# A change to a kernel

A Trainium2 kernel in Tile. Each change is traced through the code before it is run; then its result is given, and at the end why.

## The inputs

From the reference program:

~~~python
D_MODEL = 1024
BATCH = 1
SEQ = 512
DEPTH = 2
N_A = DEPTH // 2
N_B = DEPTH - N_A
MEM_LEN = 256
MEM_HEADS = 4
MEM_DH = D_MODEL // (2 * MEM_HEADS)
MEM_WIDTH = MEM_HEADS * MEM_DH
GLA_HEADS = 4
GLA_DV = D_MODEL // (2 * GLA_HEADS)
GLA_DK = GLA_DV // 2
GLA_QK = GLA_HEADS * GLA_DK
GLA_V = GLA_HEADS * GLA_DV
GLA_RANK = 16
GLA_TAU = 16.0
GLA_CHUNK = 64
NSA_HEADS = 8
NSA_GROUPS = 2
NSA_HPG = NSA_HEADS // NSA_GROUPS
NSA_DH = D_MODEL // (2 * NSA_HEADS)
NSA_WIDTH = NSA_HEADS * NSA_DH
KV_WIDTH = NSA_GROUPS * NSA_DH
CMP_BLOCK = 32
CMP_STRIDE = 16
CMP_HIDDEN = 256
SEL_BLOCK = 64
SEL_TOPN = 16
WINDOW = 512
Q_BLOCK = 128
FFN_DIM = ((8 * D_MODEL // 3 + 127) // 128) * 128
CONV_WIDTH = 3
EPS = 1e-6
A_PROJ = 2 * GLA_QK + 2 * GLA_V + GLA_RANK + MEM_WIDTH
B_PROJ = NSA_WIDTH + 3 * NSA_HEADS + MEM_WIDTH
SHARED_KV_PROJ = 6 * KV_WIDTH
F32 = jnp.float32
DEPTH_2 = 1
D_MIX = D_MODEL
SC_WIDTH = D_MIX // 4
SC_GROUPS = 4
SC_KERNEL = 3
GDN_WIDTH = D_MIX // 2
def setup_inputs(seed=0):
    out = dict(first_inputs(seed))
    for name, value in second_inputs(seed + 1).items():
        if name != "x":
            out[name + "_2"] = value
    return out
def setup_inputs(seed=0):
    import zlib
    import numpy as np
    out = dict(_drawn_inputs(seed))
    spreads = {}
    factors = {'g_mem': 8.0,
     'conv_b': 6.011,
     'a_b_alpha': 8.0,
     'a_g_head': 4.194,
     'g_kv': 8.0,
     'pe_k': 8.0,
     'w_norm_mix_2': 2.681,
     'w_gdn_norm_2': 28.567,
     'w_norm_ffn_2': 12.223,
     'w_norm_final_2': 7.743,
     'g_ffn': 3.217,
     'pe_v': 8.0}
    for name, (base, spread) in spreads.items():
        noise = np.random.default_rng([zlib.crc32(name.encode()), seed]).standard_normal(out[name].shape)
        drawn = base * np.exp(spread * noise) if base else spread * noise
        out[name] = __import__('jax').numpy.asarray(drawn.astype(out[name].dtype))
    for name, factor in factors.items():
        out[name] = (out[name] * factor).astype(out[name].dtype)
    return out
~~~

## The kernel

This version passes the check below. Parts that the changes do not touch are left out, as marked.

~~~python
import math
from contextlib import contextmanager
import numpy as np
import concourse.bacc as bacc
import concourse.bass as bass
import concourse.tile as tile
from concourse import mybir
from concourse.bass_utils import run_bass_kernel_spmd
F32 = mybir.dt.float32
F32R = mybir.dt.float32r
AF = mybir.ActivationFunctionType
ALU = mybir.AluOpType
AX = mybir.AxisListType
PSUM = bass.MemoryType.PSUM
P = 128
T = 512
D = 1024
KC = 8
FF = 2816
NJ = FF // P
EPS = 1e-6
CHUNKS = ((0, 6), (6, 12), (12, 17), (17, 22))
NEG = -1.0e30
def unit_list():
    u = []
    full = tuple(range(KC))
    def f(key, src, l, cols):
        u.append((key, src, l, full, cols, P))
    def t(key, src, l, cols):
        u.append((key + (0,), src, l, (0, 1, 2, 3), cols, len(cols)))
        u.append((key + (1,), src, l, (4, 5, 6, 7), cols, len(cols)))
# ... lines 32 to 83 left out
def unit_map():
    m, off = {}, 0
    for key, src, l, kcs, cols, width in unit_list():
        m[key] = (off, len(kcs), width)
        off += P * len(kcs) * width
    return m, off
VEC = (("gmix", 16), ("gffn", 16), ("gmem", 16), ("gkv", 8), ("gfin", 8), ("wn2", 8), ("wf2", 8),
       ("wfin2", 8), ("cw", 132), ("cb", 44), ("fc2", 132), ("sconv", 6), ("gconv", 48),
       ("ghead", 1), ("gdnn", 1), ("pek", 16), ("pev", 16), ("alog", 16), ("dtb", 16))
CST = (("ident", 128), ("masks", 1024), ("tri", 128), ("strict", 128), ("nlow", 128),
       ("nones", 128), ("negm", 128))
CPH = (("mlev", 1152), ("alibi", 512), ("cdist", 128), ("qsc", 4))
SMALL = (("walpha", 256), ("wck2", 128), ("wcv2", 128))
def offsets(spec):
    m, o = {}, 0
    for n, w in spec:
        m[n] = (o, w)
        o += w
    return m, o
def constants():
# ... lines 104 to 106 left out
    masks = np.zeros((P, 8, P))
    mlev = np.zeros((P, 9, P))
    for l in range(7):
        h = 64 >> l
        blk, up = i // (2 * h), (i // h) % 2
        masks[:, l] = (blk[:, None] == blk[None, :]) & (up[:, None] == 0) & (up[None, :] == 1)
        mid = blk * 2 * h + h
        a = i[:, None]
        hi = (a >= mid[None, :]) & (a <= i[None, :]) & (up[None, :] == 1)
        lo = (a > i[None, :]) & (a < mid[None, :]) & (up[None, :] == 0)
        mlev[:, l] = (hi | lo) / 16.0
    masks[:, 7] = np.eye(P)
    mlev[:, 7] = (i[:, None] <= i[None, :]) / 16.0
    mlev[:, 8] = (i[:, None] > i[None, :]) / 16.0
    c["masks"], c["mlev"] = masks.reshape(P, -1), mlev.reshape(P, -1)
    c["tri"] = i[:, None] <= i[None, :]
    c["strict"] = i[:, None] < i[None, :]
# ... lines 124 to 134 left out
    c["qsc"] = 0.125 * 2.0 ** (np.arange(4)[None, :] + 4 * (i[:, None] >= 64) + 1.0)
    cat = lambda spec: np.concatenate([np.asarray(c[n], np.float32).reshape(P, w) for n, w in spec], axis=1)
    return cat(CST), cat(CPH)
def layout(inp):
# ... lines 139 to 142 left out
    wp = np.zeros(total, np.float32)
    for key, src, l, kcs, cols, width in unit_list():
        w = x[src] if l is None else x[src][l]
        off = m[key][0]
        v = wp[off:off + P * len(kcs) * width].reshape(P, len(kcs), width)
        v[:, :, :len(cols)] = w.reshape(-1, P, w.shape[-1])[list(kcs)][:, :, cols].transpose(1, 0, 2)
    col = lambda a: np.asarray(a, np.float32).reshape(-1, P).T
    rep = lambda a: np.broadcast_to(np.tile(np.asarray(a, np.float32).reshape(-1), 4)[None, :], (P, 16))
    pe = lambda a: a.reshape(16, P).T
    vec = {"gmix": col(x["g_mix"]), "gffn": col(x["g_ffn"]), "gmem": col(x["g_mem"]), "gkv": col(x["g_kv"]),
# ... lines 153 to 156 left out
           "pev": pe(x["pe_v"]), "alog": rep(x["gdn_a_log_2"]), "dtb": rep(x["gdn_dt_bias_2"])}
    vec = np.concatenate([vec[n].reshape(P, w) for n, w in VEC], axis=1)
    wal = np.zeros((P, 256), np.float32)
    wal[:16] = x["a_w_alpha"][0]
    wal[16] = x["a_b_alpha"][0]
    w2 = lambda a: a.reshape(2, P, 64).transpose(1, 0, 2).reshape(P, P)
    small = np.concatenate([wal, w2(x["w_ck2"]), w2(x["w_cv2"])], axis=1)
    ck = lambda a: a.reshape(4, 4, P, 256).transpose(0, 2, 1, 3).reshape(4, P, 1024)
    wc1 = np.stack([ck(x["w_ck1"]), ck(x["w_cv1"])])
# ... lines 166 to 169 left out
    return {k: np.ascontiguousarray(v, dtype=np.float32) for k, v in out.items()}
class Net:
    def __init__(self, tc, ins, out):
        self.tc, self.nc, self.ins, self.out = tc, tc.nc, ins, out
        nc = self.nc
        self.V, self.A, self.G, self.PE = nc.vector, nc.scalar, nc.gpsimd, nc.tensor
        self.umap = unit_map()[0]
        self.voff, self.nv = offsets(VEC)
        self.coff, self.ncst = offsets(CST)
        self.n = 0
        self.flip = 0
        pool = lambda name, bufs, **k: tc.tile_pool(name=name, bufs=bufs, **k)
        self.pools = (pool("keep", 1), pool("wpool", 3), pool("xr", 16), pool("tiny", 6))
        self.stag, self.ptag = "s", "aux"
    def __enter__(self):
        self.keep, self.wpool, self.xr, self.tiny = [p.__enter__() for p in self.pools]
        return self
    def __exit__(self, *a):
        for p in reversed(self.pools):
            p.__exit__(*a)
    @contextmanager
    def phase(self, name, sbuf, psum):
        self.sbufs, self.pbufs = sbuf, psum
        with self.tc.tile_pool(name=name + "_s", bufs=1, reuse_waits="tile") as self.scr, \
                self.tc.tile_pool(name=name + "_p", bufs=1, space=PSUM, reuse_waits="tile") as self.ps:
            yield
    @contextmanager
    def stream(self, stag, ptag):
        old = self.stag, self.ptag
        self.stag, self.ptag = stag, ptag
        yield
        self.stag, self.ptag = old
    def on(self, stag, ptag, gen):
        it = iter(gen)
        while True:
            with self.stream(stag, ptag):
                try:
                    next(it)
                except StopIteration as e:
                    return e.value
            yield
    def name(self, s):
        self.n += 1
        return f"{s}{self.n}"
    def s(self, shape=(P, T), tag=None, bufs=None):
        tag = tag or self.stag
        return self.scr.tile(list(shape), F32, tag=tag, name=self.name(tag), bufs=bufs or self.sbufs[tag])
    def r(self, shape=(P, T), tag=None, bufs=None):
        return self.s(shape, tag, bufs).bitcast(F32R)
    def xsplit(self, src, gain):
        h = self.xr.tile([P, T], F32R, tag="xr", name=self.name("xh"))
        l = self.xr.tile([P, T], F32R, tag="xr", name=self.name("xl"))
        return self.split(src, gain, pair=(h, l))
    def t(self, shape, tag="t", bufs=None):
        tag = self.stag + tag
        return self.tiny.tile(list(shape), F32, tag=tag, name=self.name(tag), bufs=bufs)
    def p(self, shape=(P, T), tag=None):
        tag = tag or self.ptag
        return self.ps.tile(list(shape), F32, tag=tag, name=self.name(tag), bufs=self.pbufs[tag])
    def mm(self):
        return self.p(tag="mm")
    def v(self, name, i=0, n=1):
        o = self.voff[name][0] + i
        return self.vec[:, o:o + n]
    def c(self, name):
        o, w = self.coff[name]
        return self.cst[:, o:o + w]
    def phase_const(self, name):
        o, w = offsets(CPH)[0][name]
        t = self.s((P, w), "c_" + name, 1)
        self.nc.sync.dma_start(out=t, in_=self.ins["cph"][:, o:o + w])
        return t
    def setup(self):
        nc, sync = self.nc, self.nc.sync
        self.x = [self.keep.tile([P, T], F32, name=f"x{k}") for k in range(KC)]
        self.vec = self.keep.tile([P, self.nv], F32, name="vec")
        self.small = self.keep.tile([P, 512], F32, name="small")
        self.cst = self.keep.tile([P, self.ncst], F32, name="cst")
        sync.dma_start(out=self.vec, in_=self.ins["vec"])
        for k in range(KC):
            (sync if k % 2 else nc.scalar).dma_start(out=self.x[k], in_=self.ins["xT"][k])
        self.A.dma_start(out=self.cst, in_=self.ins["cst"])
        self.A.dma_start(out=self.small, in_=self.ins["small"])
        self.ident = self.c("ident")
        self.masks = self.c("masks").rearrange("p (l t) -> p l t", l=8)
        self.ones = self.keep.tile([P, 1], F32, name="ones")
        self.G.memset(self.ones, 1.0)
    def weights(self, *key):
        off, nk, width = self.umap[key]
        n = nk * width
        raw = self.wpool.tile([P, 1024], F32, tag="raw", name=self.name("raw"), bufs=4)
        hi = self.wpool.tile([P, 1024], F32R, tag="whi", name=self.name("whi"), bufs=3)
        lo = self.wpool.tile([P, 1024], F32R, tag="wlo", name=self.name("wlo"), bufs=3)
        self.nc.sync.dma_start(out=raw[:, :n], in_=self.ins["wp"][off:off + P * n].rearrange("(p n) -> p n", p=P))
        self.A.activation(out=hi[:, :n], in_=raw[:, :n], func=AF.Copy)
        self.V.tensor_tensor(out=lo[:, :n], in0=raw[:, :n], in1=hi[:, :n].bitcast(F32), op=ALU.subtract)
        view = lambda t: t[:, :n].rearrange("p (k w) -> p k w", k=nk)
        return view(hi), view(lo)
    def acc3(self, out, wh, wl, xh, xl, first, last):
        mm = self.PE.matmul
        mm(out=out, lhsT=wh, rhs=xh, start=first, stop=False)
        mm(out=out, lhsT=wh, rhs=xl, start=False, stop=False)
        mm(out=out, lhsT=wl, rhs=xh, start=False, stop=last)
    def proj(self, key, xs, n=T):
        wh, wl = self.weights(*key)
        ps = self.mm()
        nk = wh.shape[1]
        for k in range(nk):
            self.acc3(ps[:, :n], wh[:, k], wl[:, k], xs[k][0], xs[k][1], k == 0, k == nk - 1)
        return ps
    def proj_tok(self, key, xs, nt):
        ps = [self.p((P, 2, 256), tag="mm") for _ in range(nt // 2)]
# ... lines 282 to 295 left out
    def split(self, src, gain=None, n=T, lo_eng=None, pair=None):
        h, l = pair or (self.r()[:, :n], self.r()[:, :n])
        if gain is None:
            self.A.activation(out=h, in_=src, func=AF.Copy)
            (lo_eng or self.V).tensor_tensor(out=l, in0=src, in1=h.bitcast(F32), op=ALU.subtract)
        else:
            self.A.activation(out=h, in_=src, func=AF.Copy, scale=gain)
            self.V.scalar_tensor_tensor(out=l, in0=src, scalar=gain, in1=h.bitcast(F32), op0=ALU.mult,
                                        op1=ALU.subtract)
        return h, l
    def table(self):
        self.tc.keep_in_program_order(self.nc.scalar.preload_act_table_set("natural_log_exp_and_others"))
    def sigmoid(self, out, src):
        self.A.activation(out=out, in_=src, func=AF.Abs)
        self.A.activation(out=out, in_=out, func=AF.Exp, scale=-1.0)
        self.A.activation(out=out, in_=out, func=AF.Ln, bias=1.0)
        self.V.scalar_tensor_tensor(out=out, in0=src, scalar=0.0, in1=out, op0=ALU.min, op1=ALU.subtract)
        self.A.activation(out=out, in_=out, func=AF.Exp)
    def silu(self, x, eng=None):
        g = self.s(x.shape)
        self.sigmoid(g, x)
        (eng or self.V).tensor_tensor(out=x, in0=x, in1=g, op=ALU.mult)
    def rsqrt(self, src, shape, scale, eps):
        v, y, w = self.t(shape, "rs_v"), self.t(shape, "rs_y"), self.t(shape, "rs_w")
        self.V.tensor_scalar(out=v, in0=src, scalar1=scale, scalar2=eps, op0=ALU.mult, op1=ALU.add)
        self.A.activation(out=w, in_=v, func=AF.Ln)
        self.A.activation(out=y, in_=w, func=AF.Exp, scale=-0.5)
        self.V.tensor_tensor(out=w, in0=y, in1=y, op=ALU.mult)
        self.V.tensor_tensor(out=w, in0=w, in1=v, op=ALU.mult)
        self.V.tensor_scalar(out=w, in0=w, scalar1=-0.5, scalar2=1.5, op0=ALU.mult, op1=ALU.add)
        o = self.t(shape, "rs_o", bufs=8)
        self.V.tensor_tensor(out=o, in0=y, in1=w, op=ALU.mult)
        return o
    def bcast(self, cols, ps=None):
        ps = self.p() if ps is None else ps
        for t, c in enumerate(cols):
            self.PE.transpose(ps[:, t * P:(t + 1) * P], c.to_broadcast([P, P]), self.ident)
        return ps
    def square_sum(self, tiles, scales=None, n=T, adds=None):
        acc = None
# ... lines 336 to 347 left out
    def col_sum(self, acc, n=T):
        ps = self.p()
        for t in range(n // P):
            self.PE.matmul(out=ps[:, t:t + 1], lhsT=acc[:, t * P:(t + 1) * P], rhs=self.ones, start=True, stop=True)
        return ps[:, :n // P]
    def rstd(self, acc, n=T):
        return self.rsqrt(self.col_sum(acc, n), [P, n // P], 1.0 / D, EPS)
    def spread(self, rs, n=T):
        ps = self.bcast([rs[:, t:t + 1] for t in range(n // P)])
        R = self.s()[:, :n]
        self.V.tensor_copy(R, ps[:, :n])
        return R
    def row_rstd(self, sqs, scale, eps):
        n = len(sqs)
        ps = self.p()
        for i, q in enumerate(sqs):
            for t in range(4):
                self.PE.matmul(out=ps[:, t * n + i:t * n + i + 1], lhsT=q[:, t * P:(t + 1) * P], rhs=self.ones,
                               start=True, stop=True)
        return self.rsqrt(ps[:, :4 * n], [P, 4 * n], scale, eps)
    def stack(self, src, g, n=T):
        a, b = slice(64 * g, 64 * g + 64), slice(64 - 64 * g, 128 - 64 * g)
        o = self.r()[:, :n]
        self.A.activation(out=o[a], in_=src[a], func=AF.Copy)
        self.V.tensor_tensor(out=o[b], in0=src[a], in1=o[a].bitcast(F32), op=ALU.subtract)
        return o
    def twice(self, src, g, h, l):
        a, b = slice(64 * g, 64 * g + 64), slice(64 - 64 * g, 128 - 64 * g)
        self.A.activation(out=h[a], in_=src[a], func=AF.Copy)
        self.V.tensor_tensor(out=l[a], in0=src[a], in1=h[a].bitcast(F32), op=ALU.subtract)
        self.A.activation(out=h[b], in_=src[a], func=AF.Copy)
        self.V.tensor_copy(l[b], l[a].bitcast(F32))
    def mem_kv(self, l):
        M = 256
        xs = []
        acc = None
# ... lines 384 to 402 left out
        if l == 0:
            self.G.tensor_tensor(out=acc[:, :M], in0=acc[:, :M], in1=acc[:, M:], op=ALU.add)
            self.mem_rs = self.keep.tile([P, 2], F32, name="mem_rs")
            self.V.tensor_copy(self.mem_rs, self.rstd(acc, M))
            self.mem_R = self.keep.tile([P, M], F32, name="mem_R")
# ... lines 408 to 423 left out
    def mem_head(self, h, q, mk, mv):
        M = 256
        kT = mk[h // 2][:, h % 2]
        pt = [self.s(), self.s()]
        for half in range(2):
            ps = self.p((P, 2, M))
            mx, sm = self.t([P, 2], "mx"), self.t([P, 2], "sm")
            for i in range(2):
                t = 2 * half + i
                self.PE.matmul(out=ps[:, i], lhsT=q[:, t * P:(t + 1) * P], rhs=kT, start=True, stop=True)
            self.V.tensor_reduce(out=mx, in_=ps, axis=AX.X, op=ALU.max, negate=True)
            e = self.s((P, 2, M))
            for i in range(2):
# ... lines 437 to 446 left out
            for m in range(2):
                self.V.tensor_copy(pt[m][:, half * M:(half + 1) * M], pp[:, m])
        po = self.p()
        for m in range(2):
            self.PE.matmul(out=po, lhsT=mv[m][:, h * P:(h + 1) * P], rhs=pt[m], start=m == 0, stop=m == 1)
        return self.split(po)
    def mem_attend(self, l, name, xs, R):
        mk, mv = yield from self.mem_kv(l)
        out = []
        for h in range(4):
            ps = self.proj((name, h), xs)
            q = self.s()
            self.V.scalar_tensor_tensor(out=q, in0=ps, scalar=P ** -0.5, in1=R, op0=ALU.mult, op1=ALU.mult)
            yield
            out.append(self.mem_head(h, q, mk, mv))
            yield
        return out
    def gla(self, xs, R, rs):
        V, A, G, PE = self.V, self.A, self.G, self.PE
        ident = self.ident
        ps = self.proj(("galr",), xs)
        alr = self.s()[:32]
        G.memset(alr, 1.0)
        V.tensor_tensor(out=alr[:16], in0=ps[:16], in1=R[:16], op=ALU.mult)
        q, k = [], []
        for i in range(2):
            ps = self.proj(("gq", i), xs)
            q.append(self.s())
            V.scalar_tensor_tensor(out=q[i], in0=ps, scalar=0.125, in1=R, op0=ALU.mult, op1=ALU.mult)
            ps = self.proj(("gk", i), xs)
            k.append(self.s())
            V.tensor_tensor(out=k[i], in0=ps, in1=R, op=ALU.mult)
        la = []
        wal = self.small[:17, 0:256]
        for half in range(2):
# ... lines 482 to 490 left out
            h, lo = self.r((P, 2, 256)), self.r((P, 2, 256))
            A.activation(out=h, in_=e, func=AF.Copy)
            V.tensor_tensor(out=lo, in0=e, in1=h.bitcast(F32), op=ALU.subtract)
            la += [(h[:, i], lo[:, i]) for i in range(2)]
        ml = self.s((P, 9, P), "E").rearrange("p l t -> p (l t)")
        o, w = offsets(CPH)[0]["mlev"]
        self.nc.sync.dma_start(out=ml, in_=self.ins["cph"][:, o:o + w])
        mlev = self.scr.tile([P, 1152], F32R, tag="mlev", name="mlev", bufs=1)
        V.tensor_copy(mlev, ml)
        v = [self.s() for _ in range(4)]
        for i in range(2):
            pss = self.proj_tok(("gv", i), xs, 4)
            for t in range(4):
                A.activation(out=v[t][:, i * 256:(i + 1) * 256], in_=pss[t // 2][:, t % 2], func=AF.Copy,
                             scale=rs[:, t:t + 1])
        yield
        outs, rss = [], []
        for p in range(2):
            S = None
            po = [self.p(tag="acc") for _ in range(2)]
            for t in range(4):
                tok = slice(t * P, (t + 1) * P)
                E = self.s((P, 9, P), "E")
                el = self.t([P, 1], "el")
                for g in range(3):
                    ps = self.p((P, 3, P))
                    rhs = mlev[:, g * 384:(g + 1) * 384]
                    sl = slice(p * P, (p + 1) * P)
                    PE.matmul(out=ps, lhsT=la[t][0][:, sl], rhs=rhs, start=True, stop=False)
                    PE.matmul(out=ps, lhsT=la[t][1][:, sl], rhs=rhs, start=False, stop=True)
                    A.activation(out=E[:, 3 * g:3 * g + 3], in_=ps, func=AF.Exp)
                V.tensor_copy(el, E[:, 7, P - 1:])
                for l in range(7):
                    h = 64 >> l
                    f = lambda ap: ap.rearrange("p (b u h) -> p b u h", u=2, h=h)
                    e = f(E[:, l])
                    V.tensor_tensor(out=e[:, :, 1], in0=e[:, :, 1], in1=f(q[p][:, tok])[:, :, 1], op=ALU.mult)
                    G.tensor_tensor(out=e[:, :, 0], in0=e[:, :, 0], in1=f(k[p][:, tok])[:, :, 0], op=ALU.mult)
                V.tensor_tensor(out=E[:, 7], in0=E[:, 7], in1=q[p][:, tok], op=ALU.mult)
                V.tensor_tensor(out=E[:, 8], in0=E[:, 8], in1=k[p][:, tok], op=ALU.mult)
                for hh in range(2):
                    rows = slice(64 * hh, 64 * hh + 64)
                    hd = 2 * p + hh
                    am = self.s((P, 8, P), "am")
                    for g in range(2):
                        ps = self.p((P, 4, P))
                        for l in range(4):
                            lv = 4 * g + l
                            a, b = (E[rows, lv],) * 2 if lv < 7 else (k[p][rows, tok], q[p][rows, tok])
                            PE.matmul(out=ps[:, l], lhsT=a, rhs=b, start=True, stop=True)
                        V.tensor_tensor(out=am[:, 4 * g:4 * g + 4], in0=ps, in1=self.masks[:, 4 * g:4 * g + 4],
                                        op=ALU.mult)
                    G.tensor_tensor(out=am[:, 0:4], in0=am[:, 0:4], in1=am[:, 4:8], op=ALU.add)
                    G.tensor_tensor(out=am[:, 0:2], in0=am[:, 0:2], in1=am[:, 2:4], op=ALU.add)
                    G.tensor_tensor(out=am[:, 0], in0=am[:, 0], in1=am[:, 1], op=ALU.add)
                    o = po[hh][:, tok]
                    PE.matmul(out=o, lhsT=v[t][:, hd * P:(hd + 1) * P], rhs=am[:, 0], start=True, stop=S is None)
                    if S is not None:
                        PE.matmul(out=o, lhsT=S[rows], rhs=E[rows, 7], start=False, stop=True)
                if t == 3:
                    break
                pk = self.p((P, P))
                PE.transpose(pk, E[:, 8], ident)
                kt = self.s((P, P), "kt", 2)
                A.activation(out=kt, in_=pk, func=AF.Copy)
                pS = self.p((P, P))
                for hh in range(2):
                    rows = slice(64 * hh, 64 * hh + 64)
                    hd = 2 * p + hh
                    PE.matmul(out=pS[rows], lhsT=kt[:, rows], rhs=v[t][:, hd * P:(hd + 1) * P], start=True, stop=True)
                Sn = self.s((P, P), "S", 3)
                if S is None:
                    V.tensor_copy(Sn, pS)
                else:
                    V.scalar_tensor_tensor(out=Sn, in0=S, scalar=el, in1=pS, op0=ALU.mult, op1=ALU.add)
                S = Sn
                yield
            sqs = []
            for hh in range(2):
                o, sq = self.s(), self.s()
                A.activation(out=sq, in_=po[hh], func=AF.Square)
                V.tensor_copy(o, po[hh])
                outs.append(o)
                sqs.append(sq)
            rss.append(self.row_rstd(sqs, 1.0 / P, EPS))
            yield
        return outs, rss
    def gated_norm(self, outs, cols, gain, gates):
        cat = []
        for h in range(4):
            pb = self.bcast(cols[h])
            o = outs[h]
            self.V.scalar_tensor_tensor(out=o, in0=o, scalar=gain, in1=pb, op0=ALU.mult, op1=ALU.mult)
            self.V.tensor_tensor(out=o, in0=o, in1=gates[h], op=ALU.mult)
            cat.append(self.split(o, lo_eng=self.G))
        return cat
    def silu_gates(self, name, xs, R):
        out = []
        for i in range(4):
            ps = self.proj((name, i), xs)
            z = self.s()
            self.V.tensor_tensor(out=z, in0=ps, in1=R, op=ALU.mult)
            self.silu(z, self.G)
            out.append(z)
            yield
        return out
    def fill_a(self, xs, R):
        m = yield from self.mem_attend(0, "amq", xs, R)
        yield from self.add_proj("ao", 0, m)
        return (yield from self.silu_gates("gr", xs, R))
    def fill_b(self, xs, R):
        m = yield from self.mem_attend(1, "bmq", xs, R)
        yield from self.add_proj("bo", 0, m)
    def merge(self, *gens, rates=None):
        out, live = [None] * len(gens), list(range(len(gens)))
        while live:
            for i in list(live):
                for _ in range(rates[i] if rates else 1):
                    try:
                        next(gens[i])
                    except StopIteration as e:
                        out[i] = e.value
                        live.remove(i)
                        break
        return out
    def add_proj(self, name, part, cat, done=None):
        for u in range(4):
            wh, wl = self.weights(name, part, u)
            for i in range(2):
                o = 2 * u + i
                ps = self.mm()
                c = slice(i * P, (i + 1) * P)
                for k in range(4):
                    self.acc3(ps, wh[:, k, c], wl[:, k, c], cat[k][0], cat[k][1], k == 0, k == 3)
                self.V.tensor_tensor(out=self.x[o], in0=self.x[o], in1=ps, op=ALU.add)
                if done is not None:
                    done(o)
            yield
    def conv(self, src, taps, width, bias=None, out=None):
        V = self.V
        o = self.s() if out is None else out
        if bias is None:
            V.tensor_scalar(out=o, in0=src[:, 0:T], scalar1=taps(0), scalar2=None, op0=ALU.mult)
        else:
            V.tensor_scalar(out=o, in0=src[:, 0:T], scalar1=taps(0), scalar2=bias, op0=ALU.mult, op1=ALU.add)
        for j in range(1, width):
            V.scalar_tensor_tensor(out=o, in0=src[:, j:j + T], scalar=taps(j), in1=o, op0=ALU.mult, op1=ALU.add)
        return o
    def padded(self, ps, R, width):
        w = width - 1
        t = self.s((P, 520), "pad")
        self.G.memset(t[:, 0:w], 0.0)
        self.V.tensor_tensor(out=t[:, w:w + T], in0=ps, in1=R, op=ALU.mult)
        return t[:, :w + T]
    def ffn(self, b, xs, R, done):
        V, A, G = self.V, self.A, self.G
        def pair(j):
            pa = self.proj(("up", b, j, 0), xs)
            pad = self.padded(pa, R, 3)
            if b < 2:
                c = self.conv(pad, lambda i: self.v("cw", (3 * b + i) * NJ + j), 3, self.v("cb", b * NJ + j))
            else:
                c = self.conv(pad, lambda i: self.v("fc2", 2 * NJ * i + j), 3)
            A.activation(out=c, in_=c, func=AF.Silu)
            pb = self.proj(("up", b, j, 1), xs)
            if b < 2:
                G.tensor_tensor(out=c, in0=c, in1=R, op=ALU.mult)
                V.tensor_tensor(out=c, in0=pb, in1=c, op=ALU.mult)
            else:
                pad = self.padded(pb, R, 3)
                w = self.conv(pad, lambda i: self.v("fc2", 2 * NJ * i + NJ + j), 3)
                G.tensor_tensor(out=c, in0=c, in1=w, op=ALU.mult)
            return self.split(c, lo_eng=self.G)
        def down(ci, gs):
            for o in range(KC):
                ps = self.proj(("dn", b, ci, o), gs)
                V.tensor_tensor(out=self.x[o], in0=self.x[o], in1=ps, op=ALU.add)
                if ci == len(CHUNKS) - 1:
                    done(o)
        held = None
        for ci, (j0, j1) in enumerate(CHUNKS):
            gs = [pair(j0)]
            if held is not None:
                down(*held)
            gs += [pair(j) for j in range(j0 + 1, j1)]
            held = (ci, gs)
        down(*held)
    def feeder(self, gains, square=True, sq_scale=None):
        st = {"xs": [[] for _ in gains], "acc": None}
        def done(o):
            for i, g in enumerate(gains):
                st["xs"][i].append(self.xsplit(self.x[o], g(o)))
            if not square:
                return
            sq = self.s()
            if sq_scale is None:
                self.A.activation(out=sq, in_=self.x[o], func=AF.Square)
            else:
                self.A.activation(out=sq, in_=self.x[o], func=AF.Square, scale=sq_scale(o))
            if st["acc"] is None:
                st["acc"] = sq
            else:
                self.G.tensor_tensor(out=st["acc"], in0=st["acc"], in1=sq, op=ALU.add)
        return st, done
    def compress(self, kv):
        V, A, PE = self.V, self.A, self.PE
        flat = []
        for src, pe in zip(kv, ("pek", "pev")):
            F = [self.s((P, 8, 64)) for _ in range(2)]
# ... lines 700 to 710 left out
        for u in range(4):
            w = []
            for i in range(2):
                w.append(self.wpool.tile([P, 4, 256], F32, tag="raw", name=self.name("raw"), bufs=4))
# ... lines 715 to 720 left out
        hT = []
# ... lines 722 to 739 left out
    def nsa(self, xs, R, rs):
        V, A, G, PE = self.V, self.A, self.G, self.PE
# ... lines 742 to 762 left out
        VSW = self.s((P, 4, 256), "VSW")
# ... lines 764 to 781 left out
        VC = self.s((64, 64), "VC", 1)
        V.tensor_copy(VC, pv)
        yield
        ps = self.proj(("gl",), xs)
        glr = self.s()
        V.tensor_tensor(out=glr[:24], in0=ps[:24], in1=R[:24], op=ALU.mult)
# ... lines 788 to 790 left out
        gates = self.s((P, 4, 8, 3), "gates", 1)
# ... lines 792 to 794 left out
        def scores(j, Q, qt):
# ... lines 796 to 834 left out
            return ec, es
        def values(qt, ec, es, po):
            tok = slice(qt * P, qt * P + P)
            pt = self.p((64, P), "tp")
# ... lines 839 to 860 left out
        for j in range(4):
# ... lines 862 to 864 left out
            Q = [self.stack(t, hh) for hh in range(2)]
# ... lines 866 to 893 left out
    def stick(self, xs, R, rs):
        V, A, G, PE = self.V, self.A, self.G, self.PE
        low = self.keep.tile([P, 2, P], F32R, name="low")
# ... lines 897 to 955 left out
    def gdn_gates(self, xs, R):
        V, A, PE = self.V, self.A, self.PE
        ps = self.proj(("gab",), xs)
        row = self.s()
        V.tensor_tensor(out=row[:8], in0=ps[:8], in1=R[:8], op=ALU.mult)
# ... lines 961 to 963 left out
        k = lambda n: self.keep.tile([P, 16], F32, name=n)
        f = lambda ap: ap.rearrange("p (c h) -> p c h", c=4)
        x, g, e, beta = k("g_x"), k("g_g"), k("g_e"), k("g_beta")
        V.tensor_tensor(out=f(x), in0=pt[:, :, 0:4], in1=f(self.v("dtb", 0, 16)), op=ALU.add)
        A.activation(out=e, in_=x, func=AF.Abs)
        A.activation(out=e, in_=e, func=AF.Exp, scale=-1.0)
        A.activation(out=e, in_=e, func=AF.Ln, bias=1.0)
        V.scalar_tensor_tensor(out=x, in0=x, scalar=0.0, in1=e, op0=ALU.max, op1=ALU.add)
        A.activation(out=g, in_=self.v("alog", 0, 16), func=AF.Exp)
        V.scalar_tensor_tensor(out=g, in0=x, scalar=-1.0, in1=g, op0=ALU.mult, op1=ALU.mult)
# ... lines 974 to 977 left out
        PE.matmul(out=pc[:, 0], lhsT=self.c("tri"), rhs=g, start=True, stop=True)
        PE.matmul(out=pc[:, 1], lhsT=self.c("nones"), rhs=g, start=True, stop=True)
        Gc, nG, eG, tot, tail = k("g_c"), k("g_n"), k("g_eg"), k("g_tot"), k("g_tail")
        V.tensor_copy(Gc, pc[:, 0])
        V.tensor_scalar(out=nG, in0=pc[:, 0], scalar1=-1.0, scalar2=None, op0=ALU.mult)
        V.scalar_tensor_tensor(out=tail, in0=pc[:, 1], scalar=-1.0, in1=nG, op0=ALU.mult, op1=ALU.add)
        A.activation(out=tail, in_=tail, func=AF.Exp)
        A.activation(out=tot, in_=pc[:, 1], func=AF.Exp, scale=-1.0)
        A.activation(out=eG, in_=Gc, func=AF.Exp)
        V.tensor_tensor(out=eG, in0=eG, in1=beta, op=ALU.mult)
        return Gc, nG, eG, tot, tail, beta
    def gdn_head(self, h, xs, R, gt):
        V, A, G, PE = self.V, self.A, self.G, self.PE
# ... lines 991 to 1003 left out
        sq = []
# ... lines 1005 to 1008 left out
        rs = self.row_rstd(sq, 1.0, EPS)
        yield
        pb = self.bcast([rs[:, 2 * t:2 * t + 1] for t in range(4)])
        V.scalar_tensor_tensor(out=q, in0=q, scalar=P ** -0.5, in1=pb, op0=ALU.mult, op1=ALU.mult)
        pb = self.bcast([rs[:, 2 * t + 1:2 * t + 2] for t in range(4)])
        V.tensor_tensor(out=k, in0=k, in1=pb, op=ALU.mult)
        pb = self.bcast([col(beta, c) for c in range(4)])
        kb = self.s()
        V.tensor_tensor(out=kb, in0=k, in1=pb, op=ALU.mult)
        pg = self.bcast([col(Gc, c) for c in range(4)])
        DT, eg = self.s(), self.s()
        A.activation(out=eg, in_=pg, func=AF.Exp)
# ... lines 1021 to 1024 left out
        A.activation(out=DT, in_=DT, func=AF.Exp)
        yield
        hf = lambda: [self.s((P, 256), "h") for _ in range(2)]
        U, AT = hf(), self.s()
        ps = self.p()
# ... lines 1030 to 1036 left out
        two = lambda f: [f(slice(c * P, c * P + P)) for c in range(2)]
        W = hf()
# ... lines 1039 to 1042 left out
        tok = []
# ... lines 1044 to 1063 left out
        kt, vt = tok
        Wb, wT = hf(), hf()
        row = lambda a, i: a[:, h::4][:, 2 * i:2 * i + 2].unsqueeze(2).to_broadcast([P, 2, P])
        for i in range(2):
            V.tensor_tensor(out=c2(Wb[i]), in0=c2(W[i]), in1=row(beta, i), op=ALU.mult)
            G.tensor_tensor(out=c2(W[i]), in0=c2(W[i]), in1=row(beG, i), op=ALU.mult)
            pw = self.p((P, 256))
            two(lambda s: PE.matmul(out=pw[:, s], lhsT=kt[:, 256 * i + s.start:256 * i + s.stop], rhs=W[i][:, s],
                                    start=True, stop=True))
            A.activation(out=wT[i], in_=pw, func=AF.Copy, scale=-1.0)
        yield
        S = None
        po = self.p(tag="acc")
        for c in range(4):
            s = slice(c * P, c * P + P)
            s2 = slice(c % 2 * P, c % 2 * P + P)
            pn = self.p((P, P))
            PE.matmul(out=pn, lhsT=Wb[c // 2][:, s2], rhs=vt[:, s], start=True, stop=S is None)
            if S is not None:
                PE.matmul(out=pn, lhsT=wT[c // 2][:, s2], rhs=S, start=False, stop=True)
            vn = self.s((P, P), "vn")
            V.tensor_copy(vn, pn)
            if c < 3:
                vs = self.s((P, P), "vn")
                A.activation(out=vs, in_=pn, func=AF.Copy, scale=col(tail, c))
            yield
            if c < 3:
                pS = self.p((P, P))
                PE.matmul(out=pS, lhsT=kt[:, s], rhs=vs, start=True, stop=True)
                Sn = self.s((P, P), "S")
                if S is None:
                    V.tensor_copy(Sn, pS)
                else:
                    V.scalar_tensor_tensor(out=Sn, in0=S, scalar=col(tot, c), in1=pS, op0=ALU.mult, op1=ALU.add)
            PE.matmul(out=po[:, s], lhsT=vn, rhs=AT[:, s], start=True, stop=S is None)
            if S is not None:
                PE.matmul(out=po[:, s], lhsT=S, rhs=eg[:, s], start=False, stop=True)
            S = Sn
            yield
        o, sq = self.s(), self.s()
        A.activation(out=sq, in_=po, func=AF.Square)
        V.tensor_copy(o, po)
        rs = self.row_rstd([sq], 1.0 / P, EPS)
        return o, [rs[:, t:t + 1] for t in range(4)]
    def gdn_rest(self, k, v, q, eg, DT, AT, out):
        four = lambda f: [f(slice(c * P, c * P + P)) for c in range(4)]
        ps = self.p()
        four(lambda sl: self.PE.matmul(out=ps[:, sl], lhsT=k[:, sl], rhs=q[:, sl], start=True, stop=True))
        self.V.tensor_tensor(out=AT, in0=ps, in1=DT, op=ALU.mult)
        self.G.tensor_tensor(out=eg, in0=eg, in1=q, op=ALU.mult)
        yield
        for a in (k, v):
            ps = self.p()
            four(lambda sl: self.PE.transpose(ps[:, sl], a[:, sl], self.ident))
            out.append(self.s())
            self.A.activation(out=out[-1], in_=ps, func=AF.Copy)
            yield
    def heads(self, xs, R, gt, lag):
# ... lines 1122 to 1130 left out
                        live.discard(h)
            tick += 1
            yield
        return out
    def fill_c(self, xs, R, rs):
        a = yield from self.stick(xs, R, rs)
        b = yield from self.short_conv(xs, R)
        yield from self.add_proj("mo", 0, b + a)
        return (yield from self.silu_gates("dz", xs, R))
    def run(self):
        V = self.V
        seq = lambda g: self.merge(g)[0]
        with self.phase("a", {"s": 22, "f": 15, "E": 3, "am": 2}, {"mm": 3, "aux": 3, "acc": 2}):
            self.setup()
            self.table()
            st, done = self.feeder([lambda o: self.v("gmix", o)])
            for o in range(KC):
                done(o)
            xs = st["xs"][0]
            rs = self.rstd(st["acc"])
            R = self.spread(rs)
            (outs, rss), gates = self.merge(self.gla(xs, R, rs), self.on("f", "mm", self.fill_a(xs, R)), rates=(1, 3))
            cols = [[rss[h // 2][:, 2 * t + h % 2:2 * t + h % 2 + 1] for t in range(4)] for h in range(4)]
            cat = self.gated_norm(outs, cols, self.v("ghead"), gates)
            st, done = self.feeder([lambda o: self.v("gffn", o)])
            seq(self.add_proj("ao", 1, cat, done))
            rs = self.rstd(st["acc"])
        ffn = {"s": 44, "pad": 4}, {"mm": 6, "aux": 2}
        with self.phase("af", *ffn):
            R = self.spread(rs)
            xs = st["xs"][0]
            st, done = self.feeder([lambda o: self.v("gmix", 8 + o)])
            self.ffn(0, xs, R, done)
            self.table()
            rs = self.rstd(st["acc"])
        with self.phase("b", {"s": 29, "f": 13, "KS": 4, "VSW": 1, "hT": 3},
                        {"mm": 2, "S": 2, "tp": 2, "acc": 1, "aux": 1}):
            R = self.spread(rs)
            xs = st["xs"][0]
            ocat, _ = self.merge(self.nsa(xs, R, rs), self.on("f", "mm", self.fill_b(xs, R)), rates=(1, 1))
            st, done = self.feeder([lambda o: self.v("gffn", 8 + o)])
            seq(self.add_proj("bo", 1, ocat, done))
            rs = self.rstd(st["acc"])
        with self.phase("bf", *ffn):
            R = self.spread(rs)
            gw = self.t([P, 8], "gw", 1)
            V.tensor_tensor(out=gw, in0=self.v("gfin", 0, 8), in1=self.v("wn2", 0, 8), op=ALU.mult)
            xs = st["xs"][0]
            st, done0 = self.feeder([lambda o: gw[:, o:o + 1]])
            st2, done1 = self.feeder([], sq_scale=lambda o: self.v("gfin", o))
            def both(o):
                done0(o)
                done1(o)
# ... lines 1184 to 1189 left out
            V.tensor_tensor(out=t1, in0=t1, in1=ss, op=ALU.mult)
            r2 = self.rsqrt(t1, [P, 4], 1.0 / D, EPS)
            V.tensor_tensor(out=t2, in0=r1, in1=r2, op=ALU.mult)
        sb = {"s": 16, "f": 11, "pad": 3, "sv": 4, "vn": 4, "S": 2, "h": 16}
        for j in range(4):
            sb.update({f"e{j}": 1, f"z{j}": 1, f"m{j}": 2})
        with self.phase("c", sb, {"mm": 3, "aux": 3, "acc": 1, "sacc": 1}):
            R1 = self.spread(r1)
            R = self.spread(t2)
# ... lines 1199 to 1202 left out
            gt = self.gdn_gates(xs, R)
            heads, gates = self.merge(self.heads(xs, R, gt, (0, 10, 20, 30)),
                                      self.on("f", "mm", self.fill_c(xs, R, t2)), rates=(1, 1))
            gcat = self.gated_norm([a[0] for a in heads], [a[1] for a in heads], self.v("gdnn"), gates)
            st, done = self.feeder([lambda o: self.v("wf2", o)])
            seq(self.add_proj("mo", 1, gcat, done))
            rs = self.rstd(st["acc"])
        with self.phase("cf", *ffn):
            R = self.spread(rs)
# ... lines 1212 to 1215 left out
            R = self.spread(self.rstd(st["acc"]))
# ... lines 1217 to 1221 left out
def body(tc, ins, out):
    with Net(tc, ins, out) as net:
        net.run()
def kernel(**inputs):
    arrays = layout(inputs)
    nc = bacc.Bacc("TRN2", target_bir_lowering=False, num_devices=1)
    ins = {n: nc.dram_tensor(n, a.shape, mybir.dt.from_np(a.dtype), kind="ExternalInput").ap()
           for n, a in arrays.items()}
    out = nc.dram_tensor("yT", (KC, P, T), F32, kind="ExternalOutput").ap()
    with tile.TileContext(nc) as tc:
        body(tc, ins, out)
    r = run_bass_kernel_spmd(nc, [arrays], core_ids=[0])
    return np.ascontiguousarray(np.asarray(r.results[0]["yT"]).reshape(D, T).T)[None]
~~~

## The check

Each version is built for the chip and then run in the instruction-level simulator with its race detector on. The run must end, and the outputs must be finite and agree with the reference within bounds. A version can fail by a data race, a semaphore race, a deadlock, NaN or inf, wrong values, a read of memory that it has not written, or a refusal by the build. The simulator fills memory that was never written with NaN and refuses most reads of bytes that still belong to an earlier tile. Tile gives a tile its slot at its first write; tiles of one tag take their slots in the order in which the code first writes them, while other ready work may be reordered; a deadlock over slots is found when the kernel is built. The race detector takes semaphore waits and drains, with what follows from them, as order. Queue order serves between TensorE's matmuls and transposes, except in the row-tile case below; on another engine it does not order a compute instruction's write after an earlier compute instruction's read, whatever the distance. It also counts as data races, when nothing orders them, two engines on one PSUM bank and 32-partition quadrant, reads included; two matmuls from different row tiles of one tiling mode into one bank and quadrant; and two Pool instructions in which different Q7 cores both read or both write the same 16 partitions, the cores being counted from each operand's start partition. A wait on an engine's compute instruction covers its earlier compute instructions. Most reads of SBUF or PSUM bytes last written under another tensor's name are refused, padding included.

## Change 1, to the kernel above

~~~diff
--- before.py
+++ after.py
@@ -179,7 +179,7 @@
         self.n = 0
         self.flip = 0
         pool = lambda name, bufs, **k: tc.tile_pool(name=name, bufs=bufs, **k)
-        self.pools = (pool("keep", 1), pool("wpool", 3), pool("xr", 16), pool("tiny", 6))
+        self.pools = (pool("keep", 1), pool("wpool", 3), pool("xr", 16), pool("tiny", 4))
         self.stag, self.ptag = "s", "aux"
     def __enter__(self):
         self.keep, self.wpool, self.xr, self.tiny = [p.__enter__() for p in self.pools]
@@ -504,12 +504,13 @@
                 A.activation(out=v[t][:, i * 256:(i + 1) * 256], in_=pss[t // 2][:, t % 2], func=AF.Copy,
                              scale=rs[:, t:t + 1])
         yield
-        outs, rss = [], []
-        for p in range(2):
-            S = None
-            po = [self.p(tag="acc") for _ in range(2)]
-            for t in range(4):
-                tok = slice(t * P, (t + 1) * P)
+        S = [None, None]
+        out = self.s((P, 4, T), "go")
+        for t in range(4):
+            tok = slice(t * P, (t + 1) * P)
+            po = self.p((P, 4, P), "acc")
+            Es, els = [], []
+            for p in range(2):
                 E = self.s((P, 9, P), "E")
                 el = self.t([P, 1], "el")
                 for g in range(3):
@@ -528,53 +529,52 @@
                     G.tensor_tensor(out=e[:, :, 0], in0=e[:, :, 0], in1=f(k[p][:, tok])[:, :, 0], op=ALU.mult)
                 V.tensor_tensor(out=E[:, 7], in0=E[:, 7], in1=q[p][:, tok], op=ALU.mult)
                 V.tensor_tensor(out=E[:, 8], in0=E[:, 8], in1=k[p][:, tok], op=ALU.mult)
-                for hh in range(2):
-                    rows = slice(64 * hh, 64 * hh + 64)
-                    hd = 2 * p + hh
-                    am = self.s((P, 8, P), "am")
-                    for g in range(2):
-                        ps = self.p((P, 4, P))
-                        for l in range(4):
-                            lv = 4 * g + l
-                            a, b = (E[rows, lv],) * 2 if lv < 7 else (k[p][rows, tok], q[p][rows, tok])
-                            PE.matmul(out=ps[:, l], lhsT=a, rhs=b, start=True, stop=True)
-                        V.tensor_tensor(out=am[:, 4 * g:4 * g + 4], in0=ps, in1=self.masks[:, 4 * g:4 * g + 4],
-                                        op=ALU.mult)
-                    G.tensor_tensor(out=am[:, 0:4], in0=am[:, 0:4], in1=am[:, 4:8], op=ALU.add)
-                    G.tensor_tensor(out=am[:, 0:2], in0=am[:, 0:2], in1=am[:, 2:4], op=ALU.add)
-                    G.tensor_tensor(out=am[:, 0], in0=am[:, 0], in1=am[:, 1], op=ALU.add)
-                    o = po[hh][:, tok]
-                    PE.matmul(out=o, lhsT=v[t][:, hd * P:(hd + 1) * P], rhs=am[:, 0], start=True, stop=S is None)
-                    if S is not None:
-                        PE.matmul(out=o, lhsT=S[rows], rhs=E[rows, 7], start=False, stop=True)
-                if t == 3:
-                    break
+                Es.append(E)
+                els.append(el)
+                yield
+            for hd in range(4):
+                p, hh = divmod(hd, 2)
+                E = Es[p]
+                rows = slice(64 * hh, 64 * hh + 64)
+                am = self.s((P, 8, P), "am")
+                for g in range(2):
+                    ps = self.p((P, 4, P))
+                    for l in range(4):
+                        lv = 4 * g + l
+                        a, b = (E[rows, lv],) * 2 if lv < 7 else (k[p][rows, tok], q[p][rows, tok])
+                        PE.matmul(out=ps[:, l], lhsT=a, rhs=b, start=True, stop=True)
+                    V.tensor_tensor(out=am[:, 4 * g:4 * g + 4], in0=ps, in1=self.masks[:, 4 * g:4 * g + 4], op=ALU.mult)
+                at = self.s((P, P), "at")
+                V.tensor_reduce(out=at, in_=am.rearrange("p l t -> p t l"), axis=AX.X, op=ALU.add)
+                o = po[:, hd]
+                PE.matmul(out=o, lhsT=v[t][:, hd * P:(hd + 1) * P], rhs=at, start=True, stop=t == 0)
+                if t:
+                    PE.matmul(out=o, lhsT=S[p][rows], rhs=E[rows, 7], start=False, stop=True)
+                if hh == 0 or t == 3:
+                    continue
                 pk = self.p((P, P))
                 PE.transpose(pk, E[:, 8], ident)
-                kt = self.s((P, P), "kt", 2)
+                kt = self.s((P, P), "kt")
                 A.activation(out=kt, in_=pk, func=AF.Copy)
                 pS = self.p((P, P))
-                for hh in range(2):
-                    rows = slice(64 * hh, 64 * hh + 64)
-                    hd = 2 * p + hh
-                    PE.matmul(out=pS[rows], lhsT=kt[:, rows], rhs=v[t][:, hd * P:(hd + 1) * P], start=True, stop=True)
-                Sn = self.s((P, P), "S", 3)
-                if S is None:
+                for i in range(2):
+                    PE.matmul(out=pS[64 * i:64 * i + 64], lhsT=kt[:, 64 * i:64 * i + 64],
+                              rhs=v[t][:, (2 * p + i) * P:(2 * p + i + 1) * P], start=True, stop=True)
+                Sn = self.s((P, P), "S")
+                if t == 0:
                     V.tensor_copy(Sn, pS)
                 else:
-                    V.scalar_tensor_tensor(out=Sn, in0=S, scalar=el, in1=pS, op0=ALU.mult, op1=ALU.add)
-                S = Sn
+                    V.scalar_tensor_tensor(out=Sn, in0=S[p], scalar=els[p], in1=pS, op0=ALU.mult, op1=ALU.add)
+                S[p] = Sn
                 yield
-            sqs = []
-            for hh in range(2):
-                o, sq = self.s(), self.s()
-                A.activation(out=sq, in_=po[hh], func=AF.Square)
-                V.tensor_copy(o, po[hh])
-                outs.append(o)
-                sqs.append(sq)
-            rss.append(self.row_rstd(sqs, 1.0 / P, EPS))
-            yield
-        return outs, rss
+            A.activation(out=out[:, :, tok], in_=po, func=AF.Copy)
+        sqs = []
+        for h in range(4):
+            sq = self.s()
+            A.activation(out=sq, in_=out[:, h], func=AF.Square)
+            sqs.append(sq)
+        rs = self.row_rstd(sqs, 1.0 / P, EPS)
+        return [out[:, h] for h in range(4)], [[rs[:, 4 * t + h:4 * t + h + 1] for t in range(4)] for h in range(4)]
     def gated_norm(self, outs, cols, gain, gates):
         cat = []
         for h in range(4):
@@ -1140,7 +1140,7 @@
     def run(self):
         V = self.V
         seq = lambda g: self.merge(g)[0]
-        with self.phase("a", {"s": 22, "f": 15, "E": 3, "am": 2}, {"mm": 3, "aux": 3, "acc": 2}):
+        with self.phase("a", {"s": 18, "f": 14, "E": 3, "am": 2, "go": 1, "at": 2, "kt": 2, "S": 4}, {"mm": 3, "aux": 3, "acc": 2}):
             self.setup()
             self.table()
             st, done = self.feeder([lambda o: self.v("gmix", o)])
@@ -1149,8 +1149,7 @@
             xs = st["xs"][0]
             rs = self.rstd(st["acc"])
             R = self.spread(rs)
-            (outs, rss), gates = self.merge(self.gla(xs, R, rs), self.on("f", "mm", self.fill_a(xs, R)), rates=(1, 3))
-            cols = [[rss[h // 2][:, 2 * t + h % 2:2 * t + h % 2 + 1] for t in range(4)] for h in range(4)]
+            (outs, cols), gates = self.merge(self.gla(xs, R, rs), self.on("f", "mm", self.fill_a(xs, R)), rates=(2, 3))
             cat = self.gated_norm(outs, cols, self.v("ghead"), gates)
             st, done = self.feeder([lambda o: self.v("gffn", o)])
             seq(self.add_proj("ao", 1, cat, done))
@@ -1163,11 +1162,11 @@
             self.ffn(0, xs, R, done)
             self.table()
             rs = self.rstd(st["acc"])
-        with self.phase("b", {"s": 29, "f": 13, "KS": 4, "VSW": 1, "hT": 3},
+        with self.phase("b", {"s": 28, "f": 13, "KS": 4, "VSW": 1, "hT": 3},
                         {"mm": 2, "S": 2, "tp": 2, "acc": 1, "aux": 1}):
             R = self.spread(rs)
             xs = st["xs"][0]
-            ocat, _ = self.merge(self.nsa(xs, R, rs), self.on("f", "mm", self.fill_b(xs, R)), rates=(1, 1))
+            ocat, _ = self.merge(self.nsa(xs, R, rs), self.on("f", "mm", self.fill_b(xs, R)), rates=(2, 3))
             st, done = self.feeder([lambda o: self.v("gffn", 8 + o)])
             seq(self.add_proj("bo", 1, ocat, done))
             rs = self.rstd(st["acc"])
~~~

### Trace

1. Hunks in order.
- `tiny` pool: default bufs 6 to 4; in the printed lines this touches `rs_v`, `rs_y`, `rs_w`, `el`, `mx`, `sm`.
- `gla` loop head: `t` outer, `p` inner; new SBUF tile `go` [128,4,512]; `po` becomes one `acc` tile [128,4,128] per `t`.
- `gla` body: four heads write `po[:, hd]`; GpSimd adds replaced by a VectorE `tensor_reduce` into new tag `at`; `kt` and `S` take bufs from the phase; `po` is copied to `out`; one `row_rstd` over four heads.
- Phase a: `s` 22 to 18, `f` 15 to 14, new `go` 1, `at` 2, `kt` 2, `S` 4; rates (2,3).
- Phase b: `s` 29 to 28; rates (2,3).

2. PSUM banks. `po` is 4·128·4 = 2048 B per partition, one bank over all 128 partitions. Phase a keeps 3+3+2 = 8 banks. Before, `po[hh]` was one tile per `hh`: one bank received only the `S[rows]` matmuls of rows 0–63, the other only those of rows 64–127. Now all four heads write into one bank.

3. Does the shared bank spoil accumulation? The Trainium skill, "PSUM — Partial Sum Buffer", states that a start matmul clears the written-bits of the whole bank but not the data, and that matmuls complete in program order. At t=1: hd0 start (columns 0–127), hd0 add, hd1 start (128–255) clears hd0's bits, hd1 add. Each group closes before the next start, and `A.activation(out=out[:, :, tok], in_=po, ...)` reads data only. The sums are intact.

4. Row tiles in the bank. The matmul `lhsT=S[p][rows], rhs=E[rows, 7]` has K=64, M=128.
- t=0: `if t:` is false, so `po` gets four full K=128 matmuls only.
- t=1: hd0 uses row tile 0–63, hd1 64–127, hd2 0–63, hd3 64–127, all into one bank and all four quadrants.
- t=2 and t=3 repeat the pattern.
The check counts two matmuls from different row tiles of one tiling mode into one bank and quadrant as a race, and queue order does not serve there. The question is whether a semaphore chain orders hd1's K=64 write (call it B) after hd0's (A).

5. TensorE stream at t=1 as written: hd0 scores g0, g1; hd0 value matmul; A; hd1 scores g0, g1; hd1 value matmul; B. B follows the hd1 value matmul, which waits on `V.tensor_reduce(out=at...)` of hd1. That reduce follows the VectorE mask multiplies, which wait on hd1's score matmuls. A wait on an engine's compute instruction covers its earlier compute instructions, so B is ordered after A if A is issued before hd1's g1 scores.

6. Is that issue order fixed? Tile may reorder ready work apart from first writes per tag. hd1's scores read `E[rows 64:128]`, which is complete before hd0 starts, and need `aux` slots. `aux` has 3 slots: hd0 takes two, hd1 g0 the third, and hd1 g1 takes the slot freed by hd0's first mask multiply. `am` and `at` have 2 slots each, so hd0 and hd1 can be in flight together. Meanwhile the hd0 value matmul waits for both mask multiplies and a strided reduce over 1024 elements per partition. TensorE has hd1's scores ready during that gap, and no printed line holds them behind A. The expected order is therefore hd1 scores, hd0 value, A, hd1 value, B.

7. Under that order, what does B wait on? The reduce of hd1 has waited only on TensorE instructions earlier than A. B's inputs `S[0]` (written at t=0) and `E` also predate A. The hd1 value matmul between A and B is a full-array TensorE instruction and for the check gives queue order only. The Trainium skill, "PSUM — Partial Sum Buffer", leaves synchronisation between row tiles on one bank to software, and Tile gives two TensorE writes into one tile only queue order. The separate `po[hh]` tiles were what kept the two row tiles apart, and the hunk removes them. A and B then write one bank unordered: a data race, first at t=1, with further chances at the pairs hd1/hd2 and hd2/hd3 and at t=2, 3. It depends on the schedule, but on the likely one.

8. Other PSUM accesses. `pS[64*i:64*i+64]` uses K=128 with outputs in different quadrants, which are column tiles. Each score tile `ps` holds one `rows` value. `po` has a single reader, ScalarE, after its last matmul; with 2 `acc` slots, trip t+2 waits for the release of trip t.

9. Values and indices. `rearrange("p l t -> p t l")` with `AX.X` sums the 8 levels, all written by the two mask multiplies. The state update runs at hh=1, after both heads have read the old `S[p]`. `out[:, :, tok]` is fully written over t=0..3 before the squares read it. `row_rstd` with n=4 stores column `t*4+i`, which matches `rs[:, 4*t+h]`. `go` is fp32 SBUF and ScalarE may write it from PSUM.

10. Small tags. `S`: two live states plus one new need 3 of 4. `E`: `ml` is dead after the `mlev` copy, and two live per `t` fit in 3. `el`: two live of 4. `rsqrt` holds one each of `rs_v`, `rs_y`, `rs_w`, while `rs_o` keeps `bufs=8`. `mx` and `sm` hold two each per head.

11. Tag `s` in phase a, 18 slots. Live through `gla`: R, q×2, k×2, la×4, v×4 = 13; the `e` tiles come from lines left out. The four `sq` follow the deaths of q, k, la and v. `gated_norm` takes 8, and the feeder 2 more. The count fits in the printed lines. Tag `f` at 14 and phase b's `s` at 28 with new rates depend on `mem_kv`, `mem_head` and `nsa`, which are partly left out; a slot deadlock there can be neither shown nor excluded.

12. SBUF in phase a. Removed: 4·2 + 2 = 10 KiB. Added: `go` 8 KiB, `at` 1 KiB, one more `S` slot 0.5 KiB, total 9.5 KiB. With the smaller `tiny` pool the total shrinks.

13. Weighing. A slot deadlock would be found at build and so come first, but the printed counts show none. The one fault traced to its accesses is the pair of K=64 matmuls from row tiles 0 and 64 into the shared `po` bank. It is closed only if every A issues before the next head's scores, which step 6 makes unlikely. The forecast is a data race in `gla` at t=1.

Verdict before the run: it fails with a data race (chance of passing: 27 in 100).

### Result

The version failed with a data race.

~~~text
PsumBankConflict: PSUM bank conflict (core 0): PE WRITE(acc258_1419) and the earlier PE WRITE(acc258_1419) both use PSUM bank 6, partitions 0-31, and nothing orders them: the earlier instruction is PE instruction #774 and engine PE is only synchronized with PE instructions through #772. PSUM collision: two Tensor Engine matmuls from different row tiles (stationary operands at SBUF partitions 0 and 64, tiling mode 64x128) write the same PSUM bank quadrant (partitions 0-127 and 0-127) without ordering. The PE array runs different row tiles of one tiling mode concurrently; on trn2 this is NRT error 1004 (PSUM_COLLISION) at 4 or more fp32 columns per matmul and silently wrong sums at 1-2 columns.
Prior Instruction I-1625 :  PE Matmult out=[dt.float32@acc258_1419_set:[[512, 128], [1, 128]]] in=[dt.float32@E259_1420_set+896:[[1152, 64], [1, 128]], dt.float32@S220_1260_set:[[128, 64], [1, 128]]] start_tensor_calc=False stop_tensor_calc=True tile_size=(64, 128) tile_position=(0, 0) 
Current Instruction I-1642 :  PE Matmult out=[dt.float32@acc258_1419_set+128:[[512, 128], [1, 128]]] in=[dt.float32@E259_1420_set+74624:[[1152, 64], [1, 128]], dt.float32@S220_1260_set+8192:[[128, 64], [1, 128]]] start_tensor_calc=False stop_tensor_calc=True tile_size=(64, 128) tile_position=(64, 0) 
~~~

## Trying a fix

Steps 4 to 7 found it: prior I-1625 (PE #774) is hd0's add, offset 0, tile_position (0, 0); current I-1642 is hd1's, +128, (64, 0); PE is synchronized only through #772. Each `hh` needs its own bank again, without returning to `p` outermost.

~~~diff
--- before.py
+++ after.py
@@ -509,5 +509,5 @@
         for t in range(4):
             tok = slice(t * P, (t + 1) * P)
-            po = self.p((P, 4, P), "acc")
+            po = [self.p((P, 2, P), "acc") for _ in range(2)]
             Es, els = [], []
             for p in range(2):
@@ -547,5 +547,5 @@
                 at = self.s((P, P), "at")
                 V.tensor_reduce(out=at, in_=am.rearrange("p l t -> p t l"), axis=AX.X, op=ALU.add)
-                o = po[:, hd]
+                o = po[hh][:, p]
                 PE.matmul(out=o, lhsT=v[t][:, hd * P:(hd + 1) * P], rhs=at, start=True, stop=t == 0)
                 if t:
@@ -568,5 +568,6 @@
                 S[p] = Sn
                 yield
-            A.activation(out=out[:, :, tok], in_=po, func=AF.Copy)
+            for hh in range(2):
+                A.activation(out=out[:, hh::2, tok], in_=po[hh], func=AF.Copy)
         sqs = []
         for h in range(4):
~~~

Each bank now takes K=64 adds from one row tile only: `po[0]` heads 0 and 2, `po[1]` heads 1 and 3. Both `acc` slots serve one `t`; the next `t` waits for the ScalarE copies, which also order its writes across banks. The PSUM total stays 8 banks. The failed version already passed the build, so its slot counts held. What remains is a fault hidden later in the run, above all in phase b's left-out lines. Chance of passing: 82 in 100.

The patched version passed the check.

The patch cures the fault: each live `po` tile takes K=64 adds from one row tile, and the run, though not on a chip, bears that out. It gives up an overlap: one `t` holds both `acc` slots, where the failing version left the second for the next `t`, and it needs two copies in place of one. The rates and `tiny` 4 were not tested alone. The printed lines show no other such place.

## Why change 1 failed

The rule stands in the check's list, the message and the Trainium skill, "PSUM — Partial Sum Buffer": matmuls from different row tiles of one tiling mode may not write one bank and quadrant at once, and software must order them. Before the change each `po[hh]` was its own tile and took K=64 adds from one row tile only. With 128 fp32 columns per matmul, an overlap on a chip would raise `PSUM_COLLISION`.

The trace in hindsight. Steps 4 to 7 decided it; step 6's issue order was an inference about the scheduler, and the message's counts agree with it. Step 13's "only if" is too strong: by step 5, hd0's add need only issue before hd1's `g1` scores, not before all of hd1's scores. Step 11 left slots resting on left-out lines; the completed build and the patched version, which keeps those counts and rates, settle that `s` 18 and 28, `f` 14 and `tiny` 4 bring no deadlock. No second fault showed.

To carry over. When a change puts the outputs of several matmuls into one PSUM bank, list the tiling mode and the start partition of the stationary operand of each matmul that writes it; two different row tiles of one mode that write one quadrant of the bank need separate banks, or a semaphore wait or an explicit drain that orders them, since TensorE queue order does not separate them.
